# A change to a kernel

A Trainium2 kernel in Tile. Each change is traced through the code before it is run; then its result is given, and at the end why.

## The inputs

From the reference program:

~~~python
D_MODEL = 1024
BATCH = 1
SEQ = 256
DEPTH = 1
CONV_WIDTH = 512
CONV_KERNEL = 31
N_HEADS = 8
QK_NOPE_DIM = 64
QK_ROPE_DIM = 32
V_HEAD_DIM = 64
Q_LORA_RANK = 384
KV_LORA_RANK = 256
ROPE_THETA = 10000.0
Q_BLOCK = 128
QK_HEAD_DIM = QK_NOPE_DIM + QK_ROPE_DIM
MLA_WIDTH = N_HEADS * V_HEAD_DIM
D_FF = 2816
FFN_KERNEL = 3
N_BRANCHES = 2
NORM_EPS = 1e-6
IN_SPLITS = (2 * CONV_WIDTH, Q_LORA_RANK, KV_LORA_RANK, QK_ROPE_DIM, N_BRANCHES * D_MODEL)
D_IN = 2 * CONV_WIDTH + Q_LORA_RANK + KV_LORA_RANK + QK_ROPE_DIM + N_BRANCHES * D_MODEL
DEPTH_2 = 2
CHUNK = 64
RMS_EPS = 1e-6
POOL_WINDOWS = (2, 4, 8, 16)
N_POOL_GROUPS = len(POOL_WINDOWS)
POOL_WIDTH = D_MODEL // 2
POOL_GROUP = POOL_WIDTH // N_POOL_GROUPS
CONV_CH = D_MODEL // 2
CONV_K = 3
MIX_IN0 = POOL_WIDTH + 3 * CONV_CH
HEAD_DIM = 64
N_Q_HEADS = D_MODEL // HEAD_DIM
N_KV_HEADS = 2
Q_PER_KV = N_Q_HEADS // N_KV_HEADS
WINDOW = 128
WINDOW_CHUNKS = -(-WINDOW // CHUNK)
N_BUCKETS = 32
MAX_DISTANCE = 128
def setup_inputs(seed=0):
    out = dict(first_inputs(seed))
    for name, value in second_inputs(seed + 1).items():
        if name != "x":
            out[name + "_2"] = value
    return out
def setup_inputs(seed=0):
    import zlib
    import numpy as np
    out = dict(_drawn_inputs(seed))
    spreads = {}
    factors = {'conv_ln_b': 2.702,
     'q_norm_g': 8.0,
     'kv_norm_g': 3.246,
     'ev_norm_ffn_2': 3.09,
     'od_norm_mix_2': 3.952,
     'od_sinks_2': 64.0,
     'od_b_o_2': 10.242,
     'od_norm_ffn_2': 2.67,
     'final_norm_2': 23.222,
     'od_b_qkv_2': 3.76}
    for name, (base, spread) in spreads.items():
        noise = np.random.default_rng([zlib.crc32(name.encode()), seed]).standard_normal(out[name].shape)
        drawn = base * np.exp(spread * noise) if base else spread * noise
        out[name] = __import__('jax').numpy.asarray(drawn.astype(out[name].dtype))
    for name, factor in factors.items():
        out[name] = (out[name] * factor).astype(out[name].dtype)
    return out
~~~

## The kernel

This version passes the check below. Parts that the changes do not touch are left out, as marked.

~~~python
import math
from collections import deque
from contextlib import ExitStack
import numpy as np
import concourse.bass as bass
import concourse.bacc as bacc
import concourse.tile as tile
from concourse import mybir
from concourse.bass_utils import run_bass_kernel_spmd
F32 = mybir.dt.float32
F32R = mybir.dt.float32r
I32 = mybir.dt.int32
AF = mybir.ActivationFunctionType
ALU = mybir.AluOpType
AX = mybir.AxisListType
PSUM = bass.MemoryType.PSUM
T = 256
D = 1024
KD = 8
FF = 2816
KF = 22
FE = 3584
NE = 8
H1 = 8
EPS = 1e-6
BAND = 384
TWO_PI = 6.283185307179586
C1 = 6.28125
C2 = 0.0019350051879882812
C3 = TWO_PI - C1 - C2
NCAP = 128
EARLY = 0
MANUAL = False
N_MORE = 5
LEAD0 = 8
LEAD1 = 13
N_HALF = 5
AHEAD = 3
NBG = 5
PG = 8
HASTE = 300
CONV_FIRST = 15
BRIEF = {"hl", "bias", "xqh", "xql", "K", "Q", "gate", "V", "P", "cy", "csq"}
PLAIN = {("conv_in", 0), ("conv_in", 1)} | {("gates", i) for i in range(PG)}
N_MM = 5
N_RAW = 6
N_PAIR = 26
def _tiles(w, cols, k0=0, kn=None):
    kt = w.shape[0] // 128
    kn = kt if kn is None else kn
    v = w.reshape(kt, 128, w.shape[1])[k0:k0 + kn][:, :, cols]
    return np.ascontiguousarray(v.transpose(1, 0, 2)).reshape(128, -1)
def _span(a, n):
    return np.arange(a, a + n)
def _perm_heads():
    return np.concatenate([np.concatenate([_span(64 * i, 64), _span(64 * (8 + i), 64)]) for i in range(8)])
def _dense_chunks():
    out = []
    def full(name, tag, k, starts, n=256):
        for s in starts:
            out.append((name, tag, _span(s, n), 0, k))
    for a in (0, 512, 256, 768):
        full("w_in", "conv_in", 8, [a])
    kr = 1664
    swap = np.concatenate([_span(kr + 16, 16), _span(kr, 16)])
    rope = np.concatenate([_span(kr - 64, 64), _span(kr, 32), swap])
    qkv = np.concatenate([_span(1024, 640), rope])
    for i in range(3):
        out.append(("w_in", "lat", qkv[256 * i:256 * i + 256], 0, 8))
    full("w_in", "gates", 8, [1696 + 256 * i for i in range(EARLY)])
    for half in range(2):
        cols = []
        for h in range(4 * half, 4 * half + 4):
            b = 96 * h
            cols += [_span(b, 96), _span(b + 80, 16), _span(b + 64, 16)]
        out.append(("w_uq", "uq", np.concatenate(cols), 0, 3))
    kn = np.concatenate([_span(128 * h, 64) for h in range(8)])
    vn = kn + 64
    out.append(("w_ukv", "ukv", np.concatenate([kn, vn]), 0, 2))
    full("w_in", "gates", 8, [1696 + 256 * i for i in range(EARLY, 8)])
    full("w_conv_out", "conv_out", 4, [0, 512], 512)
    full("w_mla_out", "mla_out", 4, [0, 512], 512)
    full("w_out", "out1", 8, [0, 256, 512, 768])
    for i in range(11):
        full("w_ffn_up", "ffn1", 8, [256 * i, FF + 256 * i])
    def down(name, tag):
        for c in range(4):
            for k0, kn in ((0, 8), (8, 8), (16, 6)):
                out.append((name, tag, _span(256 * c, 256), k0, kn))
    down("w_ffn_down", "down1")
    full("ev_w_in_2", "ev_in", 8, [0, 256, 1024, 1536, 1280, 1792, 512, 768])
# ... lines 92 to 95 left out
    down("ev_ffn_down_2", "down2")
    out.append(("od_w_qkv_2", "kv", _span(1024, 256), 0, 8))
    q = _perm_heads()
    for i in range(4):
        out.append(("od_w_qkv_2", "q", q[256 * i:256 * i + 256], 0, 8))
    full("od_w_o_2", "od_out", 8, [0, 256, 512, 768])
    return out
CHUNKS = _dense_chunks()
SIZES = [len(c[2]) * c[4] for c in CHUNKS]
STARTS = np.concatenate([[0], np.cumsum(SIZES)]).astype(np.int64) * 128
_VECS = [
# ... lines 107 to 112 left out
POFF = {}
NP = 0
# ... lines 115 to 117 left out
def _vec(a):
    a = np.asarray(a)
    a = a.reshape(-1, a.shape[-1])
    r, c = a.shape
    return np.ascontiguousarray(a.reshape(r, c // 128, 128).transpose(2, 1, 0)).reshape(128, -1)
def _trig_columns():
    inv = (1.0 / (np.float32(10000.0) ** (np.arange(0, 32, 2, dtype=np.float32) / np.float32(32)))).astype(np.float32)
    p = np.arange(128)
    freq = inv[p % 16]
    turn = np.where(p < 96, 0.25, np.where(p < 112, 0.5, 0.0)).astype(np.float32)
    phase = (turn.astype(np.float64) * TWO_PI).astype(np.float32)
    return np.stack([freq, turn, phase], 1).astype(np.float32)
def _counts():
    t = np.arange(16, dtype=np.float32) + 1
    rows = [np.float32(1.0) / np.minimum(t, np.float32(w)) for w in (2, 4, 8, 16)]
    return np.broadcast_to(np.concatenate(rows).astype(np.float32), (128, 64))
def _buckets():
    nb, ex = 16, 8
    rel = np.arange(BAND) - 255
    n = np.abs(rel)
    nf = np.maximum(n, 1).astype(np.float32)
    large = ex + (np.log(nf / np.float32(ex)) / np.float32(math.log(128 / ex)) * np.float32(nb - ex)).astype(np.int32)
    large = np.minimum(large, nb - 1)
    b = np.where(rel > 0, nb, 0) + np.where(n < ex, n, large)
    return (np.arange(32)[:, None] == b[None, :]).astype(np.float32)
def _at(j, part):
    if part == 4:
        return 6 * j + 8 if j < 6 else 40
    return part + (6 * j - 2 if j else 0)
def _square_consts():
    i = np.eye(128, dtype=np.float32)
    u = np.triu(np.ones((128, 128), np.float32), 1)
    j = np.broadcast_to(np.arange(128, dtype=np.float32), (128, 128))
    return np.concatenate([i, u, j], 1)
def _layout(a):
# ... lines 153 to 157 left out
    for (name, _, cols, k0, kn), s, z in zip(CHUNKS, STARTS, SIZES):
# ... lines 159 to 176 left out
    for n, (s, c) in POFF.items():
        pv[:, s:s + c] = g[n] if n in ("trig", "count") else _vec(g[n])
    return {
        "x_t": np.ascontiguousarray(g["x"][0].reshape(T, 8, 128).transpose(2, 1, 0)).reshape(128, 2048),
# ... lines 181 to 184 left out
        "sinks": g["od_sinks_2"].reshape(1, 16),
        "final": g["final_norm_2"].reshape(1, D),
    }
class Stream:
    def __init__(self, k, srcs, plain):
        self.k, self.srcs, self.plain, self.wide, self.lead = k, srcs, plain, None, LEAD0
        self.loaded = self.split = self.used = 0
        self.halves = [(i, q) for i, (_, n) in enumerate(srcs) for q in range(1 if i in plain else -(-n // 1024))]
        self.raw, self.parts = {}, {}
    def load(self, upto):
        nc = self.k.nc
        while self.loaded < min(upto, len(self.srcs)):
            i = self.loaded
            ap, n = self.srcs[i]
            more = self.wide is not None and (i - self.wide) % (N_RAW + N_MORE) < N_MORE
            t = (self.k.more if more else self.k.raw).tile([128, 2048], F32, name="raw")
            nc.sync.dma_start(t[:, :n], ap)
            self.raw[i] = t
            self.loaded += 1
    def halve(self):
# ... lines 205 to 213 left out
        hi = self.k.whi.tile([128, 1024], F32R, name="whi")
        lo = self.k.wlo.tile([128, 1024], F32R, name="wlo")
        v = t[:, 1024 * q:1024 * q + n]
        nc.scalar.activation(hi[:, :n], v, AF.Copy)
        nc.vector.tensor_sub(lo[:, :n], v, hi[:, :n].bitcast(F32))
        self.parts.setdefault(i, []).append((hi, lo, n))
    def next(self, kn, held=0):
        i = self.used
        self.load(i + self.lead)
        while self.split < len(self.halves) and (self.halves[self.split][0] <= i or self.ahead(i) < min(AHEAD, N_HALF - 2 - held)):
            self.halve()
        self.used += 1
        cols = self.srcs[i][1] // kn
        out = []
        for hi, lo, n in self.parts.pop(i):
            out += [(hi[:, c:c + cols], lo if lo is None else lo[:, c:c + cols]) for c in range(0, n, cols)]
        return out
    def ahead(self, i):
        return sum(len(v) for j, v in self.parts.items() if j > i)
class Act:
    def __init__(self, tiles):
        self.p = tiles
    def __getitem__(self, i):
        return self.p[i // 2][:, i % 2]
class Body:
    def __init__(self, tc, ctx, aps, dbg=None, stop=None):
        self.tc, self.nc, self.ctx, self.a, self.dbg_aps, self.stop = tc, tc.nc, ctx, aps, dbg or {}, stop
        self.bg = deque()
    def dbg(self, name, act, n=128):
        if name in self.dbg_aps:
            for i, t in enumerate(act.p):
                t = t if t.dtype == F32 else t.bitcast(F32)
                self.nc.gpsimd.dma_start(self.dbg_aps[name][:n, 2 * i:2 * i + 2], t[:n])
    def par(self, name, i=0, n=1):
        s, _ = POFF[name]
        return self.vecs[:, s + i:s + i + n]
    def pair(self, name, dt=F32, shape=(128, 2, 256)):
        return (self.bp if name in BRIEF and self.bp else self.pp).tile(list(shape), dt, name=name, tag="pair")
    def act(self, name, n, dt=F32):
        return Act([self.pair(name, dt) for _ in range(n // 2)])
    def parts(self, name, n=8):
        return self.act(name + "h", n, F32R), self.act(name + "l", n, F32R)
    def row(self, name, shape=(128, 256), dt=F32):
        return self.rp.tile(list(shape), dt, name=name, tag="row")
    def small(self, name, n):
        return self.sm.tile([128, n], F32, name=name, tag=f"s{n}")
    def bank(self, shape=(128, 2, 256), name="mm", bufs=N_MM):
        return self.ps.tile(list(shape), F32, name=name, bufs=bufs)
    def aux(self, shape=(128, 2, 256)):
        return self.bank(shape, "aux", 8 - N_MM)
    def run_bg(self, n=1):
        for _ in range(n):
            while self.bg:
                g = self.bg[0]
                if next(g, "end") == "end":
                    self.bg.popleft()
                    continue
                self.bg.rotate(-1)
                break
    def drain_bg(self):
        while self.bg:
            self.run_bg()
    def mm(self, out, a, b, start, stop):
        self.nc.tensor.matmul(out, a, b, start=start, stop=stop, skip_group_check=True)
    def next(self, kn, held=0):
        self.w = self.st.next(kn, held)
    def mm3(self, ps, kn, nf, x, k0=0, first=True, last=True, c0=0):
        for k, (hi, lo) in enumerate(self.w):
            xh, xl = (None, None) if lo is None else (x[0][k0 + k], x[1][k0 + k])
            for f in range(nf):
                cs = slice(c0 + 128 * f, c0 + 128 * f + 128)
                if lo is None:
                    self.mm(ps[:, f], hi[:, cs], x[2][k0 + k], first and k == 0 and f == 0, last and k == kn - 1)
                    continue
                self.mm(ps[:, f], hi[:, cs], xh, first and k == 0 and f == 0, False)
                self.mm(ps[:, f], hi[:, cs], xl, False, False)
                self.mm(ps[:, f], lo[:, cs], xh, False, last and k == kn - 1)
    def dense(self, x, kn=8, c0=0, new=True, k0=0):
        if new:
            self.next(kn)
        ps = self.bank()
        self.mm3(ps, kn, 2, x, k0, c0=c0)
        return ps
    def halve(self, h, l, src, scale=None):
        nc = self.nc
        if scale is None:
            nc.scalar.activation(h, src, AF.Copy)
            nc.vector.tensor_sub(l, src, h.bitcast(F32))
        else:
            nc.scalar.activation(h, src, AF.Identity, scale=scale)
            nc.vector.scalar_tensor_tensor(l, src, scale, h.bitcast(F32), op0=ALU.mult, op1=ALU.subtract)
    def halve_scaled(self, dst, j, src, name):
        for f in range(2):
            self.halve(dst[0][2 * j + f], dst[1][2 * j + f], src[:, f], self.par(name, 2 * j + f))
    def stat(self):
        return {"acc": self.pair("acc"), "n": 0}
    def stat_add(self, s, v):
        nc = self.nc
        if s["n"] == 0:
            nc.scalar.activation(s["acc"], v, AF.Square)
        else:
            sq = self.pair("sq")
            nc.scalar.activation(sq, v, AF.Square)
            nc.vector.tensor_add(s["acc"], s["acc"], sq)
        s["n"] += 1
    def total(self, tiles):
        ps = self.aux()
        for i, t in enumerate(tiles):
            self.mm(ps[:, 0], self.ones, t, i == 0, i == len(tiles) - 1)
        return ps[:, 0]
    def inv_rms(self, name, ps, n):
        r = self.row(name)
        self.nc.scalar.activation(r, ps, AF.Sqrt, scale=1.0 / n, bias=self.eps)
        self.nc.vector.reciprocal(r, r)
        return r
    def stat_rms(self, name, s, n=D):
        return self.inv_rms(name, self.total([s["acc"][:, 0], s["acc"][:, 1]]), n)
    def both(self, t):
        return t[:, None, :].to_broadcast([128, 2, 256])
    def body(self):
        tc, nc, ctx, a = self.tc, self.nc, self.ctx, self.a
        self.n_raw = N_RAW
        pool = lambda n, b, **kw: ctx.enter_context(tc.tile_pool(name=n, bufs=b, **kw))
        self.cp = pool("cp", 1)
        self.raw, self.whi, self.wlo = pool("rawp", self.n_raw), pool("whip", N_HALF), pool("wlop", N_HALF)
        self.sm, self.rp, self.pp = pool("sm", 8), pool("rp", 8), pool("pp", N_PAIR)
        self.brief = ExitStack()
        self.bp = self.brief.enter_context(tc.tile_pool(name="bp", bufs=4 * N_MORE))
        self.ps = pool("psp", 1, space=PSUM)
        self.dram = pool("dramp", 1, space=bass.MemoryType.DRAM)
        if MANUAL:
            ctx.enter_context(tc.manual_schedule())
        else:
            ctx.enter_context(tc.manual_schedule(engines={mybir.EngineType.SP}))
        wd, we = a["w_dense"], a["w_exp"]
        srcs = [(bass.AP(tensor=wd.tensor, offset=wd.offset + int(s), ap=[[z, 128], [1, z]]), z)
# ... lines 350 to 354 left out
        self.vecs = self.cp.tile([128, NP], F32, name="vecs")
# ... lines 356 to 358 left out
        self.sq = self.cp.tile([128, 384], F32, name="squares")
        nc.gpsimd.dma_start(self.sq, a["squares"])
        self.ident, self.upper, self.iota = (self.sq[:, 128 * i:128 * i + 128] for i in range(3))
        self.ones = self.cp.tile([128, 128], F32, name="ones")
        nc.vector.memset(self.ones, 1.0)
        self.eps = self.cp.tile([128, 1], F32, name="eps")
        nc.vector.memset(self.eps, EPS)
        self.st.load(3)
        self.identr = self.cp.tile([128, 128], F32R, name="identr")
# ... lines 368 to 405 left out
    def block1(self):
        nc = self.nc
        u = self.cp.tile([128, 4, 286], F32, name="wide")
# ... lines 409 to 411 left out
        for i in range(2):
            x = self.xn if i else self.xg
            val, gate, z = self.dense(x), self.dense(x), self.pair("z")
            y = u[:, 2 * i:2 * i + 2, 15:271]
            if i == 0:
                nc.vector.tensor_mul(y, val, self.both(self.rstd))
                nc.vector.tensor_mul(z, gate, self.both(self.rstd))
                val, gate = y, z
            nc.scalar.activation(z, gate, AF.Sigmoid)
            nc.vector.tensor_mul(y, val, z)
        lat = self.act("lat", 6)
        kr, t = self.pair("kr"), self.pair("krt")
        for i in range(3):
            p = self.dense(self.xn)
            if i < 2:
                nc.scalar.activation(lat.p[i], p, AF.Copy)
            else:
                nc.scalar.activation(lat[4], p[:, 0], AF.Copy)
                nc.vector.tensor_mul(t[64:96, 0], p[64:96, 1], self.tg[64:96])
                nc.vector.tensor_mul(t[64:96, 1], p[96:, 1], self.tg[96:])
            self.run_bg(2)
        self.K, self.Q = self.act("K", 8), self.act("Q", 8)
# ... lines 434 to 437 left out
        for name, a, b, n in (("q", 0, 3, 384), ("kv", 3, 5, 256)):
# ... lines 439 to 442 left out
            for k in range(a, b):
                nc.vector.scalar_tensor_tensor(lat[k], lat[k], self.par(name + "_norm_g", k - a), r,
                                               op0=ALU.mult, op1=ALU.mult)
                self.halve(lp[0][k], lp[1][k], lat[k])
        gates = self.act("gate", 16)
        self.gate_i = 0
        def gate():
            p = self.dense(self.xn)
            nc.scalar.activation(gates.p[self.gate_i], p, AF.Copy)
            self.gate_i += 1
            self.run_bg(NBG)
        for _ in range(EARLY):
            gate()
        cb = self.both(self.tg)
        for half in range(2):
# ... lines 458 to 472 left out
        V = []
        for b in range(2):
            p = self.bank((128, 512))
            ts = slice(128 * b, 128 * b + 128)
            for k in range(2):
# ... lines 478 to 481 left out
                self.mm(p, kh, lo, False, k == 1)
            V.append(self.pair("V", shape=(128, 512)))
            nc.scalar.activation(V[b], p, AF.Copy)
        self.dbg("Q", self.Q, 96)
# ... lines 486 to 488 left out
        for _ in range(CONV_FIRST):
            next(conv)
        self.bg.append(conv)
        self.bg.append(self.mla(V, o))
        for _ in range(EARLY, 8):
            gate()
        self.drain_bg()
        self.dbg("ch", self.conv[0])
        with self.tc.issue_after(self.last_exp.ins):
            for g in gates.p:
                nc.scalar.activation(g, g, AF.Sigmoid)
# ... lines 500 to 514 left out
        self.dbg("x1", self.x)
    def project(self, y, gname, bias=None):
        s, xn = self.stat(), self.parts("xn")
        for j in range(4):
            self.residual(j, self.dense(y), s, xn, gname, bias)
        self.rstd, self.xn = self.stat_rms("rstd", s), xn
    def residual(self, j, ps, s, xn, gname, bias=None):
        nc = self.nc
        x = self.x.p[j]
        if bias is None:
            nc.vector.tensor_add(x, ps, x)
        else:
            for f in range(2):
                nc.vector.scalar_tensor_tensor(x[:, f], ps[:, f], self.par(bias, 2 * j + f), x[:, f],
                                               op0=ALU.add, op1=ALU.add)
        self.stat_add(s, x)
        if xn is not None:
            self.halve_scaled(xn, j, x, gname)
    def conv31(self, u):
        nc = self.nc
        y = self.act("cy", 4)
        n = 0
        for c in range(4):
# ... lines 538 to 547 left out
        for p in y.p:
            nc.vector.tensor_sub(p, p, self.both(mu))
        sq = self.act("csq", 4)
        for p, q in zip(y.p, sq.p):
            nc.scalar.activation(q, p, AF.Square)
# ... lines 553 to 558 left out
        for c in range(4):
            nc.scalar.activation(y[c], y[c], AF.Silu, scale=self.par("conv_ln_g", c), bias=self.par("conv_ln_b", c))
        yield
        for i in range(2):
            self.halve(self.conv[0].p[i], self.conv[1].p[i], y.p[i])
    def mla(self, V, o):
        nc = self.nc
        scale = 96.0 ** -0.5
        P, PT = {}, {}
        po = None
        def scores(h):
# ... lines 570 to 576 left out
            for q in range(2):
                self.last_exp = nc.scalar.activation(p[:, q], ps[:, q], AF.Exp, bias=mx[:, q:q + 1], scale=scale,
                                                     accum_out=mx[:, 2 + q:3 + q])
            nc.vector.reciprocal(mx[:, 2:], mx[:, 2:])
# ... lines 581 to 583 left out
        def turn(h):
            ps = self.aux()
            for k in range(2):
                for q in range(2):
                    nc.tensor.transpose(ps[:, k, 128 * q:128 * q + 128], P[h][:, q, 128 * k:128 * k + 128], self.ident)
            t = self.pair("PT")
            nc.scalar.activation(t, ps, AF.Copy)
            PT[h] = t
# ... lines 592 to 608 left out
    def ffn_mul(self, g, u):
        h, l = self.pair("hh", F32R), self.pair("hl", F32R)
        self.nc.vector.tensor_mul(g, g, u)
        self.halve(h, l, g)
        self.hid[0].p.append(h)
        self.hid[1].p.append(l)
    def down(self, done):
        for j in range(4):
            ps = self.bank()
            for k0, kn in ((0, 8), (8, 8), (16, 6)):
                self.next(kn)
                self.mm3(ps, kn, 2, self.hid, k0, k0 == 0, k0 == 16)
            done(j, ps)
    def ffn1(self):
# ... lines 623 to 625 left out
        for i in range(11):
            ys = []
            for part in range(2):
# ... lines 629 to 631 left out
                for f in range(2):
                    t = 22 * part + 2 * i + f
                    w = lambda j: self.par("ffn_dw_w", 3 * t + j)
                    nc.scalar.activation(y[:, f], z[:, f], AF.Identity, scale=w(1), bias=self.par("ffn_dw_b", t))
                    nc.vector.scalar_tensor_tensor(y[:, f, 1:], z[:, f, :255], w(0), y[:, f, 1:],
                                                   op0=ALU.mult, op1=ALU.add)
                    nc.vector.scalar_tensor_tensor(y[:, f, :255], z[:, f, 1:], w(2), y[:, f, :255],
                                                   op0=ALU.mult, op1=ALU.add)
                if part == 0:
                    nc.scalar.activation(y, y, AF.Silu)
                ys.append(y)
            self.ffn_mul(ys[0], ys[1])
        s, s2 = self.stat(), self.stat()
        xn, x2 = self.parts("xn"), self.act("x", 8)
        def done(j, ps):
            self.residual(j, ps, s, None, None)
            for f in (2 * j, 2 * j + 1):
                nc.scalar.activation(x2[f], self.x[f], AF.Identity, scale=self.par("norm_f_g", f))
            self.halve_scaled(xn, j, x2.p[j], "ev_norm_mix_2")
            self.stat_add(s2, x2.p[j])
# ... lines 652 to 662 left out
    def even(self):
        nc = self.nc
        rb = self.both(self.rstd)
        pw = self.pair("poolw", shape=(128, 4, 128))
        nc.gpsimd.dma_start(pw, self.a["pool_w"].rearrange("p (g c) -> p g c", g=4))
        u = self.wide
        nc.gpsimd.memset(u[:, :, :16], 0.0)
        ping = [self.cp.tile([128, 272], F32, name=f"ping{i}") for i in range(2)]
# ... lines 671 to 676 left out
        def pool():
            for g in range(4):
                ug = u[:, g, :272]
                for n in range(g + 1):
                    src, d = (ping[(n + 1) % 2] if n else ug), ping[n % 2]
                    nc.vector.tensor_add(d[:, 16:], src[:, 16:], src[:, 16 - (1 << n):272 - (1 << n)])
                yield
# ... lines 684 to 692 left out
                yield
        self.bg.append(pool())
        self.bias_table()
        cs = []
        for i in range(2):
# ... lines 698 to 702 left out
            for f in range(2):
# ... lines 704 to 706 left out
                nc.vector.scalar_tensor_tensor(c[:, f, 2:], z[:, f, :254], w(0), c[:, f, 2:], op0=ALU.mult, op1=ALU.add)
            cs.append(c)
            self.run_bg(2)
        for i in range(2):
            t = self.pair("t")
            nc.vector.tensor_mul(t, self.dense(self.xn), rb)
            nc.vector.tensor_mul(t, t, cs[i])
            self.halve(y[0].p[2 + i], y[1].p[2 + i], t)
            self.run_bg(2)
        self.drain_bg()
        self.dbg("yh", y[0])
        self.project(y, "ev_norm_ffn_2")
        self.dbg("x3", self.x)
    def ffn2(self):
        nc = self.nc
        rb = self.both(self.rstd)
        self.hid = Act([]), Act([])
        for i in range(11):
            g, u = self.pair("y"), self.pair("z")
            nc.vector.tensor_mul(g, self.dense(self.xn), rb)
            nc.scalar.activation(g, g, AF.Silu)
            nc.vector.tensor_mul(u, self.dense(self.xn), rb)
            self.ffn_mul(g, u)
        s, xn = self.stat(), self.parts("xq")
        self.bias_load()
        self.down(lambda j, ps: self.residual(j, ps, s, xn, "od_norm_mix_2"))
        self.rstd, self.xn = self.stat_rms("rstd", s), xn
        self.dbg("x4", self.x)
    def bias_table(self):
        nc = self.nc
        oh, rb = self.pair("buckets", shape=(32, BAND)), self.row("relb", (32, 16))
        nc.gpsimd.dma_start(oh, self.a["buckets"])
        nc.gpsimd.dma_start(rb, self.a["rel_bias"])
        ps = self.aux((128, BAND))
        self.mm(ps[:16], rb, oh, True, True)
        t = self.pair("band", shape=(16, BAND))
        nc.scalar.activation(t, ps[:16], AF.Copy)
        self.skew = self.dram.tile([16, 128 * BAND], F32, name="skew")
        nc.gpsimd.dma_start(self.skew.rearrange("h (q r) -> h q r", q=128),
                            t[:, None, :].to_broadcast([16, 128, BAND]))
    def bias_load(self):
        nc = self.nc
        self.bias = Act([self.pair("bias") for _ in range(8)])
        for i, t in enumerate(self.bias.p):
            src = bass.AP(tensor=self.skew.tensor, offset=self.skew.offset + 2 * i * 128 * BAND + 127,
                          ap=[[BAND - 1, 128], [128 * BAND, 2], [1, 256]])
            nc.gpsimd.dma_start(t, src)
            nc.gpsimd.memset(t[:64, :, 192:], -1e30)
            nc.gpsimd.memset(t[64:, :, :64], -1e30)
    def odd(self):
        nc, ctx = self.nc, self.ctx
        rb = self.both(self.rstd)
        self.sinks = self.small("sinks", 16)
        nc.gpsimd.dma_start(self.sinks, self.a["sinks"].partition_broadcast(128).rearrange("p a t -> p (a t)"))
        gw = self.pair("gw", shape=(128, 8, 8))
        nc.vector.tensor_mul(gw, self.par("od_router_2", 0, 64).rearrange("p (k e) -> p k e", e=NE),
                             self.par("od_norm_ffn_2", 0, 8)[:, :, None].to_broadcast([128, 8, 8]))
        kv, z = self.pair("kv"), self.pair("z")
        nc.vector.tensor_mul(z, self.dense(self.xn), rb)
        for f in range(2):
            nc.scalar.activation(kv[:, f], z[:, f], AF.Identity, bias=self.par("b_kv", f))
        ps = self.aux((128, 2, 128))
        for b in range(2):
            nc.tensor.transpose(ps[:, b], kv[:, 1, 128 * b:128 * b + 128], self.ident)
        V = self.row("V2", (128, 2, 128))
        nc.scalar.activation(V, ps, AF.Copy)
        o = self.parts("o")
        stages = [self.attend(i, kv, V, o) for i in range(8)]
        self.Q = Act([])
        live = []
        def step():
            for g in live[::-1]:
                if next(g, "end") == "end":
                    live.remove(g)
        for j in range(4):
            p, z, q = self.dense(self.xn), self.pair("z"), self.pair("q")
            nc.vector.tensor_mul(z, p, rb)
            for f in range(2):
                nc.scalar.activation(q[:, f], z[:, f], AF.Identity, bias=self.par("b_q", 2 * j + f))
            self.Q.p.append(q)
            for i in (2 * j, 2 * j + 1):
                live.append(stages[i])
                step()
        while live:
            step()
        self.brief.close()
        self.bp = None
        self.more = ctx.enter_context(self.tc.tile_pool(name="more", bufs=N_MORE, reuse_waits="tile"))
        self.st.wide, self.st.lead = self.st.loaded, LEAD1
        s = self.stat()
        self.x0 = [[self.pair("x0", shape=(128, 512)) for _ in range(2)] for _ in range(2)]
        self.xt = [[self.pair("xt", shape=(128, 512)) for _ in range(2)] for _ in range(2)]
        self.low = self.small("low", 8)
        nc.vector.tensor_scalar(self.low, self.iota[:, :NE], -8.0, None, op0=ALU.add)
        lg = self.aux((128, 2, 8))
        self.ex = {}
        for j in range(4):
            ps = self.dense(o)
            with self.tc.high_priority(offset=HASTE):
                x = self.x.p[j]
                for f in range(2):
                    nc.vector.scalar_tensor_tensor(x[:, f], ps[:, f], self.par("od_b_o_2", 2 * j + f), x[:, f],
                                                   op0=ALU.add, op1=ALU.add)
                for f in range(2):
                    for b in range(2):
                        self.mm(lg[:, b], x[:, f, 128 * b:128 * b + 128], gw[:, 2 * j + f], j + f + b == 0, j + f == 4)
                ps = self.aux()
                for f in range(2):
                    for b in range(2):
                        nc.tensor.transpose(ps[:, b, 128 * f:128 * f + 128], x[:, f, 128 * b:128 * b + 128], self.ident)
                if j == 3:
                    place = self.rank(lg)
                cs = slice(256 * (j % 2), 256 * (j % 2) + 256)
                for b in range(2):
                    nc.scalar.activation(self.x0[b][j // 2][:, cs], ps[:, b], AF.Copy)
                if j == 3:
                    place()
                    S = self.slots(0)
                    xe = self.feats(0, S)
        for x in self.x.p:
            self.stat_add(s, x)
        self.dbg("x5", self.x)
        self.weigh(s)
        self.weights(0, S, xe)
    def attend(self, i, kv, V, o):
        nc = self.nc
        s1, s0 = self.pair("s1"), self.row("s0", (128, 2, 128))
        for g in range(2):
            h, r = 8 * g + i, slice(64 * g, 64 * g + 64)
            ps = self.aux((128, BAND))
            self.mm(ps[:, :256], self.Q[i][r, 128:], kv[r, 0], True, True)
            self.mm(ps[:, 256:], self.Q[i][r, :128], kv[r, 0, :128], True, True)
            nc.vector.scalar_tensor_tensor(s1[:, g], ps[:, :256], 0.125, self.bias[h], op0=ALU.mult, op1=ALU.add)
            nc.vector.scalar_tensor_tensor(s0[:, g], ps[:, 256:], 0.125, self.bias[h][:, 128:], op0=ALU.mult, op1=ALU.add)
        m = self.small("m", 16)
        mx, nm, sm, se = (m[:, 4 * n:4 * n + 4].rearrange("p (b g) -> p b g", b=2) for n in range(4))
# ... lines 843 to 848 left out
        for b, s in ((0, s0), (1, s1)):
            for g in range(2):
                nc.scalar.activation(s[:, g], s[:, g], AF.Exp, bias=nm[:, b, g:g + 1], accum_out=sm[:, b, g:g + 1])
        nc.scalar.activation(se, se, AF.Exp)
        nc.vector.tensor_add(sm, sm, se)
# ... lines 854 to 859 left out
        for g in range(2):
            ps = self.aux((128, BAND))
            for n, t in enumerate((s0[:, g], s1[:, g, :128], s1[:, g, 128:])):
                nc.tensor.transpose(ps[:, 128 * n:128 * n + 128], t, self.ident)
            pt.append(self.pair("pt", shape=(128, BAND)))
            nc.scalar.activation(pt[g], ps, AF.Copy)
        yield
# ... lines 867 to 872 left out
    def rank(self, lg):
        nc = self.nc
        sm = lambda n: self.cp.tile([128, 2, NE], F32, name=n)
        l, c, sel = sm("l"), sm("c"), sm("sel")
        oh1, oh2 = self.oh = sm("oh1"), sm("oh2")
        m = self.tops = self.cp.tile([128, 5, 2], F32, name="tops")
        up = lambda t: t[:, :, None].to_broadcast([128, 2, NE])
        io = self.iota[:, None, :NE].to_broadcast([128, 2, NE])
        low = self.low[:, None, :].to_broadcast([128, 2, NE])
        nc.vector.tensor_copy(l, lg)
        def top(oh, mx, at):
            nc.vector.tensor_reduce(mx, l, axis=AX.X, op=ALU.max)
            nc.vector.tensor_tensor(c, l, up(mx), op=ALU.is_equal)
            nc.vector.scalar_tensor_tensor(c, c, -8.0, io, op0=ALU.mult, op1=ALU.add)
            nc.vector.tensor_reduce(at, c, axis=AX.X, op=ALU.min)
            nc.vector.tensor_tensor(oh, low, up(at), op=ALU.is_equal)
        top(oh1, m[:, 0], m[:, 2])
        nc.vector.scalar_tensor_tensor(l, oh1, -3e38, l, op0=ALU.mult, op1=ALU.add)
# ... lines 891 to 897 left out
        def place():
            nc.vector.scalar_tensor_tensor(self.place, pc[:, :2], 1.0, sel, op0=ALU.add, op1=ALU.mult)
            nc.vector.tensor_scalar(self.place, self.place, -1.0, None, op0=ALU.add)
            self.sel = sel
        return place
    def weigh(self, s):
# ... lines 904 to 911 left out
        rs = self.small("rs", 2)
        nc.scalar.activation(rs, ps[:, :, 0], AF.Sqrt, scale=1.0 / D, bias=self.eps)
        nc.vector.reciprocal(rs, rs)
        w1, w2 = m[:, 3], m[:, 4]
# ... lines 916 to 921 left out
        self.scal = self.cp.tile([128, 2, NE, 2], F32, name="scal")
# ... lines 923 to 926 left out
    def slots(self, e):
        S = self.row("S", (128, 2, NCAP))
        for b in range(2):
            self.nc.vector.tensor_scalar(S[:, b], self.iota, self.place[:, b, e:e + 1], None, op0=ALU.is_equal)
        return S
    def weights(self, e, S, xe):
        nc = self.nc
        S_t = self.row("St", (128, T), F32R)
        ps = self.aux((128, 258))
        for b in range(2):
            self.mm(ps[:, 256:], S[:, b], self.scal[:, b, e], b == 0, b == 1)
        for b in range(2):
            nc.tensor.transpose(ps[:, 128 * b:128 * b + 128], S[:, b], self.ident)
        cs = self.small("cs", 2)
        nc.vector.tensor_copy(cs, ps[:, 256:])
        nc.scalar.activation(S_t, ps[:, :256], AF.Copy)
        self.ex[e] = {"St": S_t, "cw": cs[:, 0:1], "rs": cs[:, 1:2], "x": xe}
    def feats(self, e, S):
        xe = [[self.pair("xe" + n, F32R, (128, 4, NCAP)) for _ in range(2)] for n in "hl"]
        for i in range(4):
            ps = self.aux((128, 2, NCAP))
            h, ks = i // 2, (2 * i % 4, 2 * i % 4 + 1)
            for k in ks:
                for b in range(2):
                    self.mm(ps[:, k % 2], self.x0[b][h][:, 128 * k:128 * k + 128], S[:, b], b == 0, b == 1)
            for k in ks:
                self.halve(xe[0][h][:, k], xe[1][h][:, k], ps[:, k % 2], self.par("od_norm_ffn_2", 4 * h + k))
        return xe
    def gather(self, e):
        S = self.slots(e)
        yield
        xe = self.feats(e, S)
        yield
        self.weights(e, S, xe)
    def wide_mm(self, ps, x):
        for h in range(2):
            self.next(4)
            for k, (hi, lo) in enumerate(self.w):
                xh, xl = x[0][h][:, k], x[1][h][:, k]
                self.mm(ps, xh, hi, h + k == 0, False)
                self.mm(ps, xl, hi, False, False)
                self.mm(ps, xh, lo, False, h + k == 4)
    def expert(self, e, before):
        nc = self.nc
        x = self.ex[e]
        out = [self.bank((128, 512)) for _ in range(2)]
        def turn(h):
            ps = self.aux((128, 4, NCAP))
            for k in range(4):
                nc.tensor.transpose(ps[:, k], h[:, 128 * k:128 * k + 128], self.ident)
            t = [self.pair("ht" + n, F32R, (128, 4, NCAP)) for n in "hl"]
            self.halve(t[0], t[1], ps)
            return t
        def down(j, t):
            ws = []
            for n in range(2):
                self.next(2, 2 * n if j == 6 else 0)
                ws += self.w
                if j < 6:
                    for c in range(2):
                        half(j, t, ws, c, (2 * n, 2 * n + 1))
            if j == 6:
                for c in range(2):
                    half(j, t, ws, c, range(4))
        def half(j, t, ws, c, fs):
            cs = slice(512 * c, 512 * c + 512)
            for f in fs:
                hh, hl, (hi, lo) = t[0][:, f], t[1][:, f], ws[f]
                self.mm(out[c], hh, hi[:, cs], j + f == 0, False)
                self.mm(out[c], hl, hi[:, cs], False, False)
                self.mm(out[c], hh, lo[:, cs], False, j == 6 and f == 3)
        h = None
        for j in range(8):
            if j < 7:
                g = self.bank((128, 512))
                self.wide_mm(g, x["x"])
            if j == 0:
                before()
            if h is not None:
                t = turn(h)
            if j < 7:
                u = self.bank((128, 512))
                self.wide_mm(u, x["x"])
                h = self.pair("h", shape=(128, 512))
                nc.scalar.activation(h, g, AF.Silu, scale=x["rs"])
                nc.vector.scalar_tensor_tensor(h, u, x["rs"], h, op0=ALU.mult, op1=ALU.mult)
            if j:
                down(j - 1, t)
            self.run_bg()
        o = []
        for c in range(2):
            o.append([self.pair("o" + n, F32R, (128, 512)) for n in "hl"])
            self.halve(o[c][0], o[c][1], out[c], x["cw"])
        return x["St"], o, e == 0
    def scatter(self, S_t, o, first, after=lambda b, c: None):
        for c in range(2):
            for b in range(2):
                ps = self.aux((128, 512))
                st = S_t[:, 128 * b:128 * b + 128]
                self.mm(ps, st, o[c][0], True, False)
                self.mm(ps, st, o[c][1], False, True)
                self.nc.vector.tensor_add(self.xt[b][c], ps, (self.x0 if first else self.xt)[b][c])
                after(b, c)
    def count(self):
        nc = self.nc
        pc = self.aux((128, NE))
        for b in range(2):
            self.mm(pc, self.ones, self.sel[:, b], b == 0, b == 1)
        most, top = self.small("most", 1), self.cp.tile([128, 1], I32, name="topi")
        nc.vector.tensor_reduce(most, pc, axis=AX.X, op=ALU.max)
        nc.vector.tensor_copy(top, most)
        self.late = self.cp.tile([128, 2, NE], F32, name="late")
        nc.vector.tensor_scalar(self.late, self.place, -float(NCAP), None, op0=ALU.add)
        self.most = nc.values_load(top[0:1, 0:1], min_val=0, max_val=T,
                                   skip_runtime_bounds_check_because="a count of tokens")
    def overflow(self):
        with self.tc.If(self.most > NCAP):
            for e in range(NE):
                self.late_expert(e, self.late)
    def late_expert(self, e, late):
        nc = self.nc
        we = self.a["w_exp"]
        def chunk(i, k):
            t = self.raw.tile([128, 2048], F32, name="raw")
            nc.sync.dma_start(t, we[e, i])
            return t.rearrange("p (k c) -> p k c", k=k)
        S, S_t = self.row("S", (128, 2, NCAP)), self.row("St", (128, T))
        for b in range(2):
            nc.vector.tensor_scalar(S[:, b], self.iota, late[:, b, e:e + 1], None, op0=ALU.is_equal)
        ps = self.aux((128, 258))
        for b in range(2):
            nc.tensor.transpose(ps[:, 128 * b:128 * b + 128], S[:, b], self.ident)
        for b in range(2):
            self.mm(ps[:, 256:], S[:, b], self.scal[:, b, e], b == 0, b == 1)
        nc.scalar.activation(S_t, ps[:, :256], AF.Copy)
        cs = self.small("cs", 2)
        nc.vector.tensor_copy(cs, ps[:, 256:])
        xe = []
        for h in range(2):
            ps = self.aux((128, 4, NCAP))
            xe.append(self.pair("xe", shape=(128, 4, NCAP)))
            for k in range(4):
                for b in range(2):
                    self.mm(ps[:, k], self.x0[b][h][:, 128 * k:128 * k + 128], S[:, b], b == 0, b == 1)
                nc.scalar.activation(xe[h][:, k], ps[:, k], AF.Identity, scale=self.par("od_norm_ffn_2", 4 * h + k))
        out = [self.bank((128, 512)) for _ in range(2)]
        for j in range(7):
            gu = []
            for part in range(2):
                ps = self.bank((128, 512))
                for h in range(2):
                    w = chunk(_at(j, 2 * part) + h, 4)
                    for k in range(4):
                        self.mm(ps, xe[h][:, k], w[:, k], h + k == 0, h + k == 4)
                gu.append(ps)
            t = self.pair("h", shape=(128, 512))
            nc.scalar.activation(t, gu[0], AF.Silu, scale=cs[:, 1:2])
            nc.vector.scalar_tensor_tensor(t, gu[1], cs[:, 1:2], t, op0=ALU.mult, op1=ALU.mult)
            ps = self.aux((128, 4, NCAP))
            for k in range(4):
                nc.tensor.transpose(ps[:, k], t[:, 128 * k:128 * k + 128], self.ident)
            ht = self.pair("ht", shape=(128, 4, NCAP))
            nc.scalar.activation(ht, ps, AF.Copy)
            for f in range(4):
                if f % 2 == 0:
                    w = chunk(_at(j, 4) + f // 2, 2)
                for c in range(2):
                    self.mm(out[c], ht[:, f], w[:, f % 2, 512 * c:512 * c + 512], j + f == 0, j + f == 9)
        for c in range(2):
            o = self.pair("o", shape=(128, 512))
            nc.scalar.activation(o, out[c], AF.Copy, scale=cs[:, 0:1])
            for b in range(2):
                py = self.aux((128, 512))
                self.mm(py, S_t[:, 128 * b:128 * b + 128], o, True, True)
                nc.vector.tensor_add(self.xt[b][c], py, self.xt[b][c])
    def moe(self):
        nc = self.nc
        last = None
        for e in range(NE):
            if e + 1 < NE:
                self.bg.append(self.gather(e + 1))
            if e == 1:
                self.count()
            last_out = last
            last = self.expert(e, lambda: last_out and self.scatter(*last_out))
            self.drain_bg()
        fin = [self.cp.tile([128, 512], F32, name=f"final{c}") for c in range(2)]
        for c in range(2):
            nc.gpsimd.dma_start(fin[c], self.a["final"][:, 512 * c:512 * c + 512].partition_broadcast(128)
                                .rearrange("p a t -> p (a t)"))
        ss, y = self.small("ss", 4), {}
        def after(b, c):
            sq = self.pair("sq", shape=(128, 512))
            nc.scalar.activation(sq, self.xt[b][c], AF.Square, accum_out=ss[:, 2 * b + c:2 * b + c + 1])
            y[b, c] = self.pair("y", shape=(128, 512))
            nc.vector.tensor_mul(y[b, c], self.xt[b][c], fin[c])
        self.scatter(*last)
        self.overflow()
        for b in range(2):
            for c in range(2): after(b,c)
        r = self.small("r", 2)
        v = ss.rearrange("p (b c) -> p b c", c=2)
        nc.vector.tensor_add(r, v[:, :, 0], v[:, :, 1])
        nc.scalar.activation(r, r, AF.Sqrt, scale=1.0 / D, bias=self.eps)
        nc.vector.reciprocal(r, r)
        for b in range(2):
            for c in range(2):
                t = y[b, c]
                if c:
                    nc.scalar.activation(t, t, AF.Copy, scale=r[:, b:b + 1])
                else:
                    nc.vector.tensor_scalar(t, t, r[:, b:b + 1], None, op0=ALU.mult)
                (nc.scalar if c else nc.sync).dma_start(
                    self.a["out"][0, 128 * b:128 * b + 128, 512 * c:512 * c + 512], t)
def _program(tc, aps, dbg=None, stop=None):
    with ExitStack() as ctx:
        Body(tc, ctx, aps, dbg, stop).body()
def kernel(**inputs):
    arrays = _layout(inputs)
    nc = bacc.Bacc("TRN2", target_bir_lowering=False, num_devices=1)
    aps = {n: nc.dram_tensor(n, v.shape, mybir.dt.from_np(v.dtype), kind="ExternalInput").ap()
           for n, v in arrays.items()}
    aps["out"] = nc.dram_tensor("out", (1, T, D), F32, kind="ExternalOutput").ap()
    with tile.TileContext(nc) as tc:
        _program(tc, aps)
    r = run_bass_kernel_spmd(nc, [arrays], core_ids=[0])
    return r.results[0]["out"]
~~~

## The check

Each version is built for the chip and then run in the instruction-level simulator with its race detector on. The run must end, and the outputs must be finite and agree with the reference within bounds. A version can fail by a data race, a semaphore race, a deadlock, NaN or inf, wrong values, a read of memory that it has not written, or a refusal by the build. The simulator fills memory that was never written with NaN and refuses most reads of bytes that still belong to an earlier tile. Tile gives a tile its slot at its first write; tiles of one tag take their slots in the order in which the code first writes them, while other ready work may be reordered; a deadlock over slots is found when the kernel is built.

## Change 1, to the kernel above

~~~diff
--- before.py
+++ after.py
@@ -40,7 +40,7 @@
 PG = 8
 HASTE = 300
 CONV_FIRST = 15
-BRIEF = {"hl", "bias", "xqh", "xql", "K", "Q", "gate", "V", "P", "cy", "csq"}
+BRIEF = {"late_xe", "late_h", "late_ht", "late_o", "hl", "bias", "xqh", "xql", "K", "Q", "gate", "V", "P", "cy", "csq"}
 PLAIN = {("conv_in", 0), ("conv_in", 1)} | {("gates", i) for i in range(PG)}
 N_MM = 5
 N_RAW = 6
@@ -754,7 +754,7 @@
             nc.gpsimd.memset(t[:64, :, 192:], -1e30)
             nc.gpsimd.memset(t[64:, :, :64], -1e30)
     def odd(self):
-        nc, ctx = self.nc, self.ctx
+        nc = self.nc
         rb = self.both(self.rstd)
         self.sinks = self.small("sinks", 16)
         nc.gpsimd.dma_start(self.sinks, self.a["sinks"].partition_broadcast(128).rearrange("p a t -> p (a t)"))
@@ -791,7 +791,8 @@
             step()
         self.brief.close()
         self.bp = None
-        self.more = ctx.enter_context(self.tc.tile_pool(name="more", bufs=N_MORE, reuse_waits="tile"))
+        self.brief = ExitStack()
+        self.more = self.brief.enter_context(self.tc.tile_pool(name="more", bufs=N_MORE, reuse_waits="tile"))
         self.st.wide, self.st.lead = self.st.loaded, LEAD1
         s = self.stat()
         self.x0 = [[self.pair("x0", shape=(128, 512)) for _ in range(2)] for _ in range(2)]
@@ -1040,10 +1041,13 @@
         self.most = nc.values_load(top[0:1, 0:1], min_val=0, max_val=T,
                                    skip_runtime_bounds_check_because="a count of tokens")
     def overflow(self):
+        self.brief.close()
+        self.bp = self.ctx.enter_context(self.tc.tile_pool(name="late", bufs=4 * N_MORE, reuse_waits="tile"))
         with self.tc.If(self.most > NCAP):
+            last = None
             for e in range(NE):
-                self.late_expert(e, self.late)
-    def late_expert(self, e, late):
+                last = self.late_expert(e, last)
+    def late_expert(self, e, last):
         nc = self.nc
         we = self.a["w_exp"]
         def chunk(i, k):
@@ -1051,8 +1055,9 @@
             nc.sync.dma_start(t, we[e, i])
             return t.rearrange("p (k c) -> p k c", k=k)
         S, S_t = self.row("S", (128, 2, NCAP)), self.row("St", (128, T))
-        for b in range(2):
-            nc.vector.tensor_scalar(S[:, b], self.iota, late[:, b, e:e + 1], None, op0=ALU.is_equal)
+        with self.tc.issue_after(last.ins) if last else ExitStack():
+            for b in range(2):
+                nc.vector.tensor_scalar(S[:, b], self.iota, self.late[:, b, e:e + 1], None, op0=ALU.is_equal)
         ps = self.aux((128, 258))
         for b in range(2):
             nc.tensor.transpose(ps[:, 128 * b:128 * b + 128], S[:, b], self.ident)
@@ -1064,7 +1069,7 @@
         xe = []
         for h in range(2):
             ps = self.aux((128, 4, NCAP))
-            xe.append(self.pair("xe", shape=(128, 4, NCAP)))
+            xe.append(self.pair("late_xe", shape=(128, 4, NCAP)))
             for k in range(4):
                 for b in range(2):
                     self.mm(ps[:, k], self.x0[b][h][:, 128 * k:128 * k + 128], S[:, b], b == 0, b == 1)
@@ -1079,13 +1084,13 @@
                     for k in range(4):
                         self.mm(ps, xe[h][:, k], w[:, k], h + k == 0, h + k == 4)
                 gu.append(ps)
-            t = self.pair("h", shape=(128, 512))
+            t = self.pair("late_h", shape=(128, 512))
             nc.scalar.activation(t, gu[0], AF.Silu, scale=cs[:, 1:2])
             nc.vector.scalar_tensor_tensor(t, gu[1], cs[:, 1:2], t, op0=ALU.mult, op1=ALU.mult)
             ps = self.aux((128, 4, NCAP))
             for k in range(4):
                 nc.tensor.transpose(ps[:, k], t[:, 128 * k:128 * k + 128], self.ident)
-            ht = self.pair("ht", shape=(128, 4, NCAP))
+            ht = self.pair("late_ht", shape=(128, 4, NCAP))
             nc.scalar.activation(ht, ps, AF.Copy)
             for f in range(4):
                 if f % 2 == 0:
@@ -1093,12 +1098,13 @@
                 for c in range(2):
                     self.mm(out[c], ht[:, f], w[:, f % 2, 512 * c:512 * c + 512], j + f == 0, j + f == 9)
         for c in range(2):
-            o = self.pair("o", shape=(128, 512))
+            o = self.pair("late_o", shape=(128, 512))
             nc.scalar.activation(o, out[c], AF.Copy, scale=cs[:, 0:1])
             for b in range(2):
                 py = self.aux((128, 512))
                 self.mm(py, S_t[:, 128 * b:128 * b + 128], o, True, True)
-                nc.vector.tensor_add(self.xt[b][c], py, self.xt[b][c])
+                last = nc.vector.tensor_add(self.xt[b][c], py, self.xt[b][c])
+        return last
     def moe(self):
         nc = self.nc
         last = None
@@ -1110,7 +1116,7 @@
             last_out = last
             last = self.expert(e, lambda: last_out and self.scatter(*last_out))
             self.drain_bg()
-        fin = [self.cp.tile([128, 512], F32, name=f"final{c}") for c in range(2)]
+        fin = [self.pair("final", shape=(128, 512)) for _ in range(2)]
         for c in range(2):
             nc.gpsimd.dma_start(fin[c], self.a["final"][:, 512 * c:512 * c + 512].partition_broadcast(128)
                                 .rearrange("p a t -> p (a t)"))
~~~

### Trace

1. Hunks, in order.
 - `BRIEF` gains four `late_*` names. `pair` then sends them to `self.bp` when that is set.
 - `odd` drops its local `ctx`.
 - `more` (5 slots of 8 KiB) is entered on a new `self.brief` rather than on `ctx`.
 - `overflow` closes `self.brief`, opens pool `late` (20 slots, `reuse_waits="tile"`) and threads `last` through the experts.
 - In `late_expert` the write of `S` goes under `issue_after(last.ins)`, and `self.late` replaces the argument.
 - `xe`, `h`, `ht` and `o` are renamed to `late_*`.
 - The final add is stored in `last` and returned.
 - `fin` moves from `cp` (two own tiles) to tag `pair` of `pp`.

2. Names. Is `ctx` still read in `odd`? The body of `odd` is printed whole, and the only use was the `more` line, which now names `self.brief`. `self.ctx` is set in `__init__`, so `self.ctx.enter_context` in `overflow` resolves. `self.late` is set in `count()`, which runs at `e == 1`, before `overflow`. The bare `ExitStack()` in the conditional `with` is a valid empty context for expert 0. These names are sound.

3. Does anything take a tile from `more` after it is closed? `Stream.load` is the only user: `(self.k.more if more else self.k.raw)`. It is called from `Stream.next`, whose last calls come from expert 7's `down(6, t)`. By then `self.load(i + self.lead)` with lead 13 has reached `len(self.srcs)`, since i is near the end and the loop is bounded by `min(upto, len(self.srcs))`. `late_expert`'s `chunk` draws from `self.raw`, not `more`. After the close no tile is requested from `more`.

4. Can tiles of `more` still be unread in time when `late` overlays them? At the close, all their halving instructions have been traced. The accesses are ACT `activation(hi...)` and DVE `tensor_sub(lo...)`, with SP DMAs as writers. `late` is opened with `reuse_waits="tile"`, the same argument with which `more` overlays `bp`. Tile tracks each tile's accessors and emits the waits at the overlaying tile's first write. The first such write is expert 0's `late_xe`, an ACT `activation`. It also depends on `S`, on `self.place` and on `self.x0`. The exact form of the wait inside an `If` is builder behaviour that is not printed. Nothing printed removes the wait, and the `raw` tiles in the same branch also inherit releases from before the branch.

5. Space. `more` holds 5 × 2048 × 4 = 40,960 bytes per partition. `late` holds 20 tiles of 512 floats, 20 × 2048 = 40,960 bytes: `late_xe` is 4 × 128 floats, and `late_h` and `late_o` are 512. `bp` was 20 × 2048 = 40,960 as well. `cp` shrinks by 2 × 2048 = 4,096 bytes. Is the stack order kept? After `more` no other SBUF pool is entered before its close in the printed lines; `moe` and `expert` enter none. So `late` fits in the hole that `more` leaves, and `ctx` unwinds it first at the end.

6. Slots of `late`. Expert 0 first writes `late_xe` twice, then for j = 0 to 6 one `late_h` and one `late_ht`, then two `late_o`: 2 + 14 + 2 = 18. Expert 1 takes slots 19 and 20 for `late_xe`, then reuses a slot that expert 0 has freed for its first `late_h`. The old tile is one of expert 0's, read only in expert 0 (`late_xe[0]`, for one, last by matmuls of j = 6). No reader of the old tile waits on a writer of the new one. A middle trip, expert 4, has at most 2 + 2 + 2 + 2 live tiles. Expert 7 is alike. No slot cycle exists here.

7. Does the new ordering edge close a cycle? The edge runs from expert e's last `tensor_add(self.xt[1][1], ...)` to expert e+1's two DVE writes of `S`. The add waits for `py`, thus for `late_o`, `out`, all seven j, and expert e's own `S`. None of these needs expert e+1's `S`. Both ends sit on DVE, and both are traced inside the same `If`, so the edge does not leave the block. Is `.ins` available on the returned value? `self.last_exp.ins` is used the same way on an ACT result. SP's DMAs may run ahead for expert e+1, up to the 6 `raw` slots, each freed by matmuls of earlier chunks. Those DMAs do not wait on `S`, and expert e's chunks come first on SP, so the prefetch cannot block them.

8. PSUM in the branch. `out` takes 2 of the 5 `mm` banks and `gu` takes 2 more. `aux` has 3, used for `ps`, then `xe`'s `ps`, the transposes and `py`. The diff alters none of these counts. The serialising edge only reduces overlap between experts.

9. `fin` in `pp`. The DMA on the GpSimd queue is its first write, before `self.scatter(*last)`. Which `pair` tiles are held then? Four `x0`, four `xt`, four `o` of expert 7 and the two `fin` make 14 of 26. Expert 7's `xe`, `h` and `ht` become free as matmuls finish. Later come `sq` four times and `y` four times, at most 8 more, giving 22. The `xt` tiles were first written in expert 1's `before`, so they precede `fin` in tag order. `scatter` itself takes no `pair` tile in `pp`. Could `fin` take a slot whose freeing waits on `fin`? `fin` is read only by `tensor_mul(y[b, c], ...)` after the branch, and the earlier tiles depend on none of that. The queue is legal too: DRAM to SBUF, float32 on both sides, shape [128, 512].

10. Are `fin`'s bytes safe across the branch? Previously the branch's `xe`, `h`, `ht` and `o` shared `pp`. Now they use `late`, so no `pp` tile is first written inside the `If`. `fin` stays allocated until its last read in `after`, so `sq` and `y` get other slots.

11. Does `self.bp` being set divert any tile after the branch? The names used later are `sq` and `y`, and neither is in `BRIEF`. While experts 0 to 7 run, `self.bp` is still None, so names such as `h` and `o` stay in `pp`.

12. Operands and values in the late path. `S` compares `iota` with `self.late[:, b, e:e + 1]`, the same [128, 1] scalar as before. `late_xe` is float32 in SBUF, written by ACT from PSUM and read by TensorE as before. `xt` is read and rewritten by the same adds. After the branch, `after` reads `xt`, taken or not. If the branch is skipped, no `late` tile is read afterwards. The arithmetic is unchanged.

13. Weighing. No fault was met. The riskiest new access is expert 0's first write of `late_xe` over bytes of `more`; it closes on `reuse_waits="tile"` together with the tracked ACT and DVE halvings, and on the equal 40,960 bytes. What remains uncertain is how a pool opened outside the `If` and first written inside it takes its reuse waits. The left-out parts of `body` and `halve` were not judged. The forecast is a pass.

Verdict before the run: it passes the check (chance of passing: 83 in 100).

### Result

The version passed the check.

## Why change 1 passed

A near version deadlocked:

~~~text
DeadlockException: Deadlock detected!
Tile xe_17046 (needed by I-17032, BassTileConditionalBlock from kernel.py::1043) is waiting for a slot of tag 'pair' of pool 'pp' (bufs=26); only 10 of that tag's slots are held (by final_17011, final_17012, x0_7883, x0_7884, x0_7885, x0_7886, xt_7887, xt_7888, xt_7889, xt_7890), but this control-flow block can't start until as many are free as its body uses.
If the tiles on a line above must be live at the same time, raise bufs= for their tag or give some of them another tag.
  line 1153, in kernel: with tile.TileContext(nc) as tc:
~~~

From that version to this one (the hunks that bear on the fault; one other is left out):

~~~diff
--- before.py
+++ after.py
@@ -41,5 +41,5 @@
 HASTE = 300
 CONV_FIRST = 15
-BRIEF = {"hl", "bias", "xqh", "xql", "K", "Q", "gate", "V", "P", "cy", "csq"}
+BRIEF = {"late_xe", "late_h", "late_ht", "late_o", "hl", "bias", "xqh", "xql", "K", "Q", "gate", "V", "P", "cy", "csq"}
 PLAIN = {("conv_in", 0), ("conv_in", 1)} | {("gates", i) for i in range(PG)}
 N_MM = 5
@@ -792,5 +792,6 @@
         self.brief.close()
         self.bp = None
-        self.more = ctx.enter_context(self.tc.tile_pool(name="more", bufs=N_MORE, reuse_waits="tile"))
+        self.brief = ExitStack()
+        self.more = self.brief.enter_context(self.tc.tile_pool(name="more", bufs=N_MORE, reuse_waits="tile"))
         self.st.wide, self.st.lead = self.st.loaded, LEAD1
         s = self.stat()
@@ -1041,4 +1042,6 @@
                                    skip_runtime_bounds_check_because="a count of tokens")
     def overflow(self):
+        self.brief.close()
+        self.bp = self.ctx.enter_context(self.tc.tile_pool(name="late", bufs=4 * N_MORE, reuse_waits="tile"))
         with self.tc.If(self.most > NCAP):
             last = None
@@ -1067,5 +1070,5 @@
         for h in range(2):
             ps = self.aux((128, 4, NCAP))
-            xe.append(self.pair("xe", shape=(128, 4, NCAP)))
+            xe.append(self.pair("late_xe", shape=(128, 4, NCAP)))
             for k in range(4):
                 for b in range(2):
@@ -1082,5 +1085,5 @@
                         self.mm(ps, xe[h][:, k], w[:, k], h + k == 0, h + k == 4)
                 gu.append(ps)
-            t = self.pair("h", shape=(128, 512))
+            t = self.pair("late_h", shape=(128, 512))
             nc.scalar.activation(t, gu[0], AF.Silu, scale=cs[:, 1:2])
             nc.vector.scalar_tensor_tensor(t, gu[1], cs[:, 1:2], t, op0=ALU.mult, op1=ALU.mult)
@@ -1088,5 +1091,5 @@
             for k in range(4):
                 nc.tensor.transpose(ps[:, k], t[:, 128 * k:128 * k + 128], self.ident)
-            ht = self.pair("ht", shape=(128, 4, NCAP))
+            ht = self.pair("late_ht", shape=(128, 4, NCAP))
             nc.scalar.activation(ht, ps, AF.Copy)
             for f in range(4):
@@ -1096,5 +1099,5 @@
                     self.mm(out[c], ht[:, f], w[:, f % 2, 512 * c:512 * c + 512], j + f == 0, j + f == 9)
         for c in range(2):
-            o = self.pair("o", shape=(128, 512))
+            o = self.pair("late_o", shape=(128, 512))
             nc.scalar.activation(o, out[c], AF.Copy, scale=cs[:, 0:1])
             for b in range(2):
~~~

The place most likely to break was the entry to `with self.tc.If(self.most > NCAP):`. The deciding rule comes from the near version's message: the block cannot start until as many slots are free as its body uses.

There, `late_expert` took `xe`, `h`, `ht` and `o` from tag `pair` of `pp` (26 slots). Ten were held: four `x0`, four `xt`, two `final`. `x0` and `xt` are read inside the block, and `fin` in `after` behind it, so none can be freed before it starts. Sixteen stayed free, and the message shows that this was too few. One expert writes 2 + 14 + 2 = 18 such tiles; the exact demand is not printed.

The renamed tiles, the `BRIEF` names and `self.bp = self.ctx.enter_context(self.tc.tile_pool(name="late", bufs=4 * N_MORE, reuse_waits="tile"))` send all four kinds to 20 slots that nothing holds. The body then takes no `pair` slot of `pp`. Closing `self.brief` returns the 40,960 bytes of `more`, which is what `late` needs.

The kernel before the change held only the eight `x0` and `xt` tiles there, with `final` in `cp`. That left 18 free, likely just enough.

The trace in hindsight. The forecast was right. Step 10 decided it: "no `pp` tile is first written inside the `If`". It used that for `fin`'s bytes, though, and no step states the rule that a block needs its body's slots free at entry. Step 6 looked for a slot cycle in running order only, and step 13 ranked the overlay of `more` as the riskiest place.

Recounted: 18 tiles per expert, 40,960 bytes for each pool, and at most 22 of 26 in step 9.

Step 4 rested on a guess about when the reuse waits are emitted, and on the left-out part of `halve`. The pass settles that doubt only for the paths that the simulator executed; the chip is not run.

To carry over. When a tile that lives across a `tc.If` moves into a pool tag that the block's body also uses, count the slots still held at the block's entry against those its body needs. Giving the body's tiles a pool of their own takes them out of that count.
